# One transformer layer: two feed-forwards, a token mixer and cross-attention

A Trainium2 kernel in Tile, and a series of changes to it. Each change is traced through the code, then its result is given.

The kernel registers its work in a `Stream`: units, each with one weight load and a group of matmuls, and callbacks that run a given number of units later. While tracing unit u, `emit` first splits the weights of unit u + 2 (u + 1 below `FIRST`) into `F32R` high and low parts on the scalar and vector engines, and issues the load three units beyond each split. Matmuls accumulate in four PSUM tiles of tag `ps`; some feed-forward blocks use a seven-product scheme (`seven`) that holds all four. The residual lives in DRAM tiles `X` and passes through SBUF tiles of tag `sg`, while `xs` and `ys` hold the split activations. Data dependencies and slot releases order the engines, with a few explicit ordering edges added.

## The inputs

The reference program's inputs, by name, type and shape:

~~~text
x: float32 [1, 256, 2048]
mem: float32 [1, 256, 2048]
ffn1_norm: float32 [1, 2048]
ffn1_w_gate: float32 [1, 2048, 5632]
ffn1_w_up: float32 [1, 2048, 5632]
ffn1_w_down: float32 [1, 5632, 2048]
mix_norm: float32 [1, 2048]
w_in: float32 [1, 2048, 4112]
pool_w: float32 [1, 4, 256, 256]
pool_scale: float32 [1, 1024]
gla_w_a2: float32 [1, 16, 512]
gla_b_a: float32 [1, 512]
gla_head_norm: float32 [1, 1024]
w_out: float32 [1, 2048, 2048]
xattn_norm: float32 [1, 2048]
mem_norm: float32 [1, 2048]
xattn_w_q: float32 [1, 2048, 2048]
xattn_w_kv: float32 [1, 2048, 4096]
xattn_w_o: float32 [1, 2048, 2048]
ffn2_norm: float32 [1, 2048]
ffn2_w_gate: float32 [1, 2048, 5632]
ffn2_w_up: float32 [1, 2048, 5632]
ffn2_w_down: float32 [1, 5632, 2048]
final_norm: float32 [2048]
~~~

## The kernel

This version passes the check below. Parts that the changes do not touch are left out, as marked.

~~~python
from contextlib import ExitStack
import concourse.bass as bass
import concourse.tile as tile
from concourse import mybir
from concourse.masks import make_identity
F32 = mybir.dt.float32
F32R = mybir.dt.float32r
AF = mybir.ActivationFunctionType
ALU = mybir.AluOpType
AX = mybir.AxisListType
PSUM = bass.MemoryType.PSUM
P = 128
D = 2048
S = 256
M = 256
FF = 5632
KT = D // P
NB = 512
CH = 64
H = 4
DK = 128
DV = 256
EPS = 1e-6
XHD = D // H
WINDOWS = (2, 4, 8, 16)
PAD = 16
G_FFN1, G_MIX, G_X, G_MEM, G_FFN2, G_PS, G_HN, G_BA, G_END = 0, 16, 32, 48, 64, 80, 88, 96, 100
class Stream:
    AHEAD = 2
    RAW = 3
    FIRST = 4
    def __init__(self):
        self.items = []
        self.units = []
        self.pending = []
    def _flush(self):
        due = [f for n, f in self.pending if n <= 0]
        self.pending = [(n, f) for n, f in self.pending if n > 0]
        self.items += [(None, f) for f in due]
    def op(self, f, after=0):
        self.pending.append((after, f))
        self._flush()
    def unit(self, load, f, split=None, prepare=None):
        self.items.append((len(self.units), f))
        self.units.append((load, split, prepare))
        self.pending = [(n - 1, h) for n, h in self.pending]
        self._flush()
    def emit(self, load, prepare, split):
        done, w, late = -1, {}, []
        for u, f in self.items:
            if u is None:
                f()
                continue
            ahead = 1 if u < self.FIRST else self.AHEAD
            while done < min(u + ahead, len(self.units) - 1):
                done += 1
                while late:
                    late.pop(0)()
                if done + 1 < len(self.units):
                    prepare(done + 1, self.units[done + 1][2])
                w[done], rest = split(done, self.units[done][1])
                def finish(done=done, rest=rest):
                    if rest:
                        rest()
                    if done + self.RAW < len(self.units):
                        load(done + self.RAW)
                if rest:
                    late.append(finish)
                else:
                    finish()
            f(*w.pop(u))
def build(ctx, tc, I, out):
    nc = tc.nc
    st = Stream()
    head = ctx.enter_context(tc.tile_pool(name="head", bufs=1))
    main = ctx.enter_context(tc.tile_pool(name="main", bufs=1))
    wpool = ctx.enter_context(tc.tile_pool(name="wpool", bufs=1))
    const = ctx.enter_context(tc.tile_pool(name="const", bufs=1))
    tmp = ctx.enter_context(tc.tile_pool(name="tmp", bufs=1))
    psum = ctx.enter_context(tc.tile_pool(name="psum", bufs=4, space=PSUM))
    scope = {"stack": None}
    def open_scope(name):
        def f():
            scope["stack"] = ExitStack()
            scope["pool"] = scope["stack"].enter_context(
                tc.tile_pool(name=name, bufs=1, reuse_waits="tile")
            )
        return f
    def close_scope():
        scope["stack"].close()
        scope["stack"] = None
    def ptile(name):
        return psum.tile([P, 2, NB], F32, tag="ps", name=name)
    def four(ps):
        return ps.rearrange("p a (b c) -> p (a b) c", c=S)
    cnt = [0]
    def uid(s):
        cnt[0] += 1
        return f"{s}{cnt[0]}"
    def ctile():
        return scope["pool"].tile([P, 2, S], F32, tag="c", name=uid("c"), bufs=2)
    def ttile():
        return scope["pool"].tile([P, 2, S], F32, tag="t", name=uid("t"), bufs=3)
    LINE = 32
    def whole_lines(pool, shape, dt, tag, name, bufs=1):
        n = 1
        for s in shape[1:]:
            n *= s
        t = pool.tile([shape[0], -(-n // LINE) * LINE], dt, tag=tag, name=name, bufs=bufs)[:, :n]
        if len(shape) == 3:
            t = t.rearrange("p (a b) -> p a b", b=shape[2])
        elif len(shape) == 4:
            t = t.rearrange("p (a b c) -> p a b c", b=shape[2], c=shape[3])
        return t
    def ctl(name, shape):
        return whole_lines(const, shape, F32, name, name)
    ident = head.tile([P, P], F32, tag="ident", name="ident")
    make_identity(nc, ident)
    ones = const.tile([P, P], F32, tag="ones", name="ones")
    nc.vector.memset(ones, 1.0)
    invc = ctl("invc", [P, PAD])
    for t in range(PAD):
        nc.gpsimd.memset(invc[:, t : t + 1], 1.0 / (t + 1))
    gains = ctl("gains", [P, G_END])
    Rcol = ctl("Rcol", [P, 2])
    Rm = ctl("Rm", [P, 2])
    ss = ctl("ss", [P, 2, 8])
    sums = ctl("sums", [P, 2])
    chain = ctl("chain", [P, 2, 8])
    dram = ctx.enter_context(tc.tile_pool(name="dram", bufs=1, space=bass.MemoryType.DRAM))
    X = [dram.tile([S, 2 * NB], F32, tag=f"X{b}", name=f"X{b}") for b in range(2)]
    xs = main.tile([P, KT, 2, S], F32R, tag="xs", name="xs")
    ys = main.tile([P, KT, 2, S], F32R, tag="ys", name="ys")
    def gcol(i):
        return gains[:, i : i + 1]
    def bc(r, n=2):
        return r.unsqueeze(1).to_broadcast([P, n, r.shape[1]])
    def f32(ap):
        return ap.bitcast(F32)
    def rsqrt(dst, sums, n, w):
        v, r = chain[:, 0, :w], chain[:, 1, :w]
        nc.vector.tensor_scalar(
            out=v, in0=sums, scalar1=0.25 / n, scalar2=0.25 * EPS, op0=ALU.mult, op1=ALU.add
        )
        nc.scalar.activation(r, v, AF.Sqrt)
        nc.vector.reciprocal(out=dst, in_=r)
        if w == 1:
            nc.vector.tensor_scalar(
                out=v, in0=v, scalar1=dst, scalar2=r, op0=ALU.mult, op1=ALU.add
            )
        else:
            nc.vector.tensor_tensor(out=v, in0=v, in1=dst, op=ALU.mult)
            nc.vector.tensor_tensor(out=v, in0=v, in1=r, op=ALU.add)
        nc.vector.reciprocal(out=dst, in_=v)
    def diagonal(col):
        d = scope["pool"].tile([P, P], F32, tag="diag", name=uid("diag"), bufs=4)
        nc.vector.tensor_scalar_mul(d, ident, col)
        return d
    def spread(ps, t, d):
        nc.tensor.matmul(ps[:, t * P : (t + 1) * P], ones, d, start=True, stop=True)
    def split_scaled(dst, kt, src, scale):
        hi = nc.scalar.activation(dst[:, kt, 0, :], src, AF.Copy, scale=scale)
        nc.vector.scalar_tensor_tensor(
            out=dst[:, kt, 1, :], in0=src, scalar=scale, in1=f32(dst[:, kt, 0, :]),
            op0=ALU.mult, op1=ALU.subtract,
        )
        return hi
    def split(hi, lo, src):
        nc.scalar.copy(hi, src)
        nc.vector.tensor_tensor(out=lo, in0=src, in1=f32(hi), op=ALU.subtract)
    def split_pair(dst, kt, src):
        split(dst[:, kt : kt + 2, 0, :], dst[:, kt : kt + 2, 1, :], src)
    def row_squares(src, c):
        for h in range(2):
            j = tmp.tile([P, S], F32, tag="j", name=uid("j"), bufs=2)
            nc.scalar.activation(j, src[h], AF.Square, accum_out=ss[:, h, c : c + 1])
    diag, rows = {}, {}
    def finish_norm(n, spread_too=True):
        nc.vector.tensor_reduce(out=sums, in_=ss[:, :, :n], axis=AX.X, op=ALU.add)
        rsqrt(Rcol, sums, D, 2)
        if spread_too:
            diag["R"] = [diagonal(Rcol[:, t : t + 1]) for t in range(2)]
    def spread_norm():
        ps = ptile(uid("ps"))
        for t in range(2):
            spread(ps[:, 0, :], t, diag["R"][t])
        R = rows["R"] = scope["pool"].tile([P, S], F32, tag="R", name=uid("R"))
        nc.vector.tensor_copy(R, ps[:, 0, :S])
    def joined(ps, dst, scale=None):
        c = ctile()
        nc.scalar.copy(c, ps[:, :, S:])
        nc.vector.tensor_tensor(out=dst, in0=ps[:, :, :S], in1=c, op=ALU.add)
        if scale is not None:
            nc.vector.tensor_tensor(out=dst, in0=dst, in1=bc(scale), op=ALU.mult)
    def block_a(srcs, act, evict, delays=(0, 1)):
        n_k = 4 * len(srcs)
        held = {}
        def unit(gi):
            def fn(wh, wl):
                if gi == 0:
                    held["ps"] = [ptile(uid("pa")) for _ in range(2)]
                wh, wl = (w.rearrange("p (k n) -> p k n", n=NB) for w in (wh, wl))
                for kk in range(4):
                    k = 4 * gi + kk
                    last = k == n_k - 1
                    a = act[:, k]
                    for n in range(4):
                        ps = held["ps"][n // 2][:, n % 2, :]
                        cols = slice(n * P, (n + 1) * P)
                        parts = [(ps, wh[:, kk, cols], a.rearrange("p a b -> p (a b)")),
                                 (ps[:, S:], wl[:, kk, cols], a[:, 0, :])]
                        if last:
                            parts.reverse()
                        for i, (o, w, x) in enumerate(parts):
                            nc.tensor.matmul(
                                o, w, x, start=k == 0 and i == 0, stop=last and i == 1
                            )
            return fn
        for gi, src in enumerate(srcs):
            st.unit(src, unit(gi))
        for p in range(2):
            st.op(lambda p=p: evict(p, held["ps"][p]), delays[p])
    def products(ps, act, k, h, wh, wl, first, last):
        tok = slice(h * P, (h + 1) * P)
        parts = [(act[:, k, 0, tok], wh), (act[:, k, 0, tok], wl), (act[:, k, 1, tok], wh)]
        for i, (a, w) in enumerate(parts):
            nc.tensor.matmul(ps, a, w, start=first and i == 0, stop=last and i == 2)
    def block_t(srcs, act, evict, delays=(0, 0)):
        n_k = 2 * len(srcs)
        held = {}
        def unit(gi):
            def fn(wh, wl):
                if gi == 0:
                    held["ps"] = [ptile(uid("pt")) for _ in range(2)]
                wh, wl = (w.rearrange("p (k j n) -> p k j n", j=2, n=NB) for w in (wh, wl))
                for j in range(2):
                    for kk in range(2):
                        k = 2 * gi + kk
                        for h in range(2):
                            products(held["ps"][j][:, h, :], act, k, h, wh[:, kk, j], wl[:, kk, j],
                                     k == 0, k == n_k - 1)
            return fn
        for gi, src in enumerate(srcs):
            st.unit(src, unit(gi))
        for j in range(2):
            st.op(lambda j=j: evict(j, held["ps"][j]), delays[j])
    def part_sums(act, ext, i, g):
        t = scope["pool"].tile([P, 4 * NB], F32, tag="T", name=uid("T"))
        a = t[:, :NB].rearrange("p (k s) -> p k s", k=2)
        e = t[:, NB : 2 * NB].rearrange("p (n s) -> p n s", n=4)
        nc.vector.tensor_tensor(
            out=a, in0=f32(act[:, 2 * g : 2 * g + 2, 0, :]), in1=f32(act[:, 2 * g : 2 * g + 2, 1, :]),
            op=ALU.add,
        )
        a11, a21, a12, a22 = (a[:, k, h * P : (h + 1) * P] for k in range(2) for h in range(2))
        nc.vector.tensor_tensor(out=e[:, 3], in0=a11, in1=a21, op=ALU.subtract)
        nc.vector.tensor_tensor(out=e[:, 1], in0=a22, in1=a21, op=ALU.subtract)
        nc.vector.scalar_tensor_tensor(
            out=e[:, 2], in0=e[:, 1], scalar=-1.0, in1=a11, op0=ALU.mult, op1=ALU.subtract
        )
        nc.vector.tensor_tensor(out=e[:, 0], in0=a12, in1=e[:, 2], op=ALU.add)
        split(ext[:, i, 0], ext[:, i, 1], e)
    def add_weights(u, raw):
        t = scope["pool"].tile([P, 4 * NB], F32, tag="T", name=f"T{u}")
        w = raw.rearrange("p (b n) -> p b n", n=NB)
        v = t.rearrange("p (b n) -> p b n", n=NB)
        nc.vector.tensor_tensor(
            out=v[:, 0:2], in0=w[:, 1:3], in1=w[:, 0:1].to_broadcast([P, 2, NB]), op=ALU.add
        )
        nc.vector.tensor_tensor(out=v[:, 2], in0=v[:, 0], in1=w[:, 2], op=ALU.add)
        nc.vector.tensor_tensor(out=v[:, 3], in0=v[:, 2], in1=w[:, 3], op=ALU.add)
        return t
    def split_seven(u, raw, t):
        th, tl = (
            wpool.tile([P, 4 * NB], F32R, tag=n, name=f"{n}{u}", bufs=st.AHEAD + 1)
            for n in ("wh", "wl")
        )
        split(th, tl, t)
        parts = [x.rearrange("p (b n) -> p b n", n=NB) for x in (th, tl)]
        if True:
            r = [
                scope["pool"].tile([P, 3 * NB], F32R, tag=n, name=f"{n}{u}", bufs=2)
                for n in ("xh", "xl")
            ]
            split(*r, raw[:, NB:])
            parts.extend(x.rearrange("p (b n) -> p b n", n=NB) for x in r)
        return [parts], None
    def seven(banks, act, ext, i, g, first, later, weights):
        th, tl, rh, rl = weights
        k0, k1, lo, hi = 2 * g, 2 * g + 1, slice(0, P), slice(P, S)
        a11, a12, a22 = ([act[:, k, p, t] for p in range(2)] for k, t in ((k0, lo), (k1, lo), (k1, hi)))
        n4, n1, s2, s3 = ([ext[:, i, p, n] for p in range(2)] for n in range(4))
        table = {
            "P1": (a11, rh[:, 0], rl[:, 0]), "P3": (n4, rh[:, 1], rl[:, 1]),
            "P2": (a12, rh[:, 2], rl[:, 2]), "P5": (n1, th[:, 0], tl[:, 0]),
            "P7": (s3, th[:, 1], tl[:, 1]), "P6": (s2, th[:, 2], tl[:, 2]),
            "P4": (a22, th[:, 3], tl[:, 3]),
        }
        order = ("P1", "P7", "P5", "P6", "P2", "P3", "P4") if first else (
            "P1", "P2", "P3", "P7", "P5", "P6", "P4")
        for n in order:
            (a, b), wh, wl = table[n]
            for j, (x, w) in enumerate(((a, wh), (a, wl), (b, wh))):
                nc.tensor.matmul(
                    banks[n], x, w, start=first and j == 0,
                    stop=not later and n in ("P1", "P5", "P6", "P7") and j == 2,
                )
    def block_s(srcs, act, ext, pairs, evict, delays=(0, 0)):
        held, n = {}, len(srcs)
        def open_banks():
            a, b, c, d = (ptile(uid("pt")) for _ in range(4))
            held["ps"] = (d, c)
            held["parts"] = (a, b)
            held["banks"] = {
                "P1": a[:, 0], "P6": a[:, 1], "P7": b[:, 0], "P5": b[:, 1],
                "P2": c[:, 0], "P4": c[:, 1], "P3": d[:, 0],
            }
        def unit_s(g):
            def fn(weights):
                if g == pairs[0]:
                    open_banks()
                seven(held["banks"], act, ext, pairs.index(g), g, g == pairs[0], g != pairs[-1],
                      weights)
            return fn
# ... lines 325 to 334 left out
        def combine():
            e = held["e"] = scope["pool"].tile([P, 4, NB], F32, tag="sg", name=uid("sg"), bufs=2)
# ... lines 337 to 343 left out
        def join(j):
            e = held["e"][:, 0:2] if j else held["e"][:, 2:4]
            nc.vector.tensor_tensor(
                out=e, in0=held["ps"][j], in1=e, op=ALU.add if j else ALU.subtract
            )
            evict(j, e)
# ... lines 350 to 356 left out
        for j in (1, 0):
            st.op(lambda j=j: join(j), delays[j])
    def block_b(srcs, act, evict, delay=0):
        n_k = 4 * len(srcs)
        held = {}
        def unit(gi):
            def fn(wh, wl):
                if gi == 0:
                    held["ps"] = ptile(uid("pb"))
                wh, wl = (w.rearrange("p (k n) -> p k n", n=NB) for w in (wh, wl))
                for kk in range(4):
                    k = 4 * gi + kk
                    for h in range(2):
                        products(held["ps"][:, h, :], act, k, h, wh[:, kk], wl[:, kk],
                                 k == 0, k == n_k - 1)
            return fn
        for gi, src in enumerate(srcs):
            st.unit(src, unit(gi))
        st.op(lambda: evict(held["ps"]), delay)
    def wload(dst, w, k0, n, n0, cols=NB):
        nc.sync.dma_start(
            dst, w[k0 * P : (k0 + n) * P, n0 : n0 + cols].rearrange("(k p) n -> p k n", p=P)
        )
    def wblock(w, n0, k0=0, nk=KT):
        def src(k):
            return lambda raw: wload(raw.rearrange("p (k n) -> p k n", n=NB), w, k, 4, n0)
        return [src(k0 + k) for k in range(0, nk, 4)]
    loaded = []
    def wwide(w, n0, k0=0, nk=KT):
        def src(k):
            def load(raw):
                raw = raw.rearrange("p (k n) -> p k n", n=2 * NB)
                if len(loaded) < 3:
                    for kk in range(2):
                        parts = (0, NB) if not loaded else (0,)
                        for c in parts:
                            n = 2 * NB // len(parts)
                            wload(raw[:, kk : kk + 1, c : c + n], w, k + kk, 1, n0 + c, n)
                            next(first_loads, None)
                else:
                    wload(raw, w, k, 2, n0, 2 * NB)
                loaded.append(1)
            return load
        return [src(k0 + k) for k in range(0, nk, 2)]
    def wtwo(wa, wb, n0, k0=0, nk=KT):
        def src(k):
            def load(raw):
                raw = raw.rearrange("p (k j n) -> p k j n", j=2, n=NB)
                for j, w in enumerate((wa, wb)):
                    wload(raw[:, :, j, :], w, k, 2, n0)
            return load
        return [src(k0 + k) for k in range(0, nk, 2)]
    def gain_columns(names, queue):
        t = rows["gain"] = scope["pool"].tile([P, P], F32, tag="gain", name=uid("gain"), bufs=2)
        nc.vector.memset(t, 0.0)
        for name, at, n in names:
            queue.dma_start(t[at : at + n, :], I[name].rearrange("o (k p) -> (o k) p", p=P))
    def turn_gains(lo, hi):
        ps = ptile(uid("pgain"))
        nc.tensor.transpose(ps[:, 0, :P], rows["gain"], ident)
        nc.vector.tensor_copy(gains[:, lo:hi], ps[:, 0, lo:hi])
    xrows = {}
    def x_tile(b):
        xrows[b] = scope["pool"].tile([P, 2, 2 * NB], F32, tag="sg", name=uid("x"), bufs=2)
        return xrows[b]
    def load_x(c):
        b = c // 4
        if c % 4 == 0:
            x_tile(b)
        at = (c % 4) * S
        nc.sync.dma_start(
            xrows[b][:, :, at : at + S],
            I["x"][0].rearrange("(h p) d -> p h d", p=P)[:, :, c * S : (c + 1) * S],
        )
    def first_load_order():
        for c in range(1, 8):
            load_x(c)
            yield
    first_loads = first_load_order()
    def x_cols(c, n):
        b = c // (2 * NB)
        return xrows[b][:, :, c - b * 2 * NB : c - b * 2 * NB + n]
    def x_chunk(c):
        v = ptile(uid("px"))[:, 0, :].rearrange("p (a b) -> p a b", a=2)
        k = 2 * c
        for j in range(2):
            for h in range(2):
                nc.tensor.transpose(
                    v[:, j, h * P : (h + 1) * P], x_cols((k + j) * P, P)[:, h], ident
                )
        for j in range(2):
            rows["hi", c] = split_scaled(xs, k + j, v[:, j, :], gcol(G_FFN1 + k + j))
    def x_squares(c):
        with tc.issue_after(rows["hi", c].ins):
            row_squares([x_cols(c * S, S)[:, h] for h in range(2)], c)
    def more_gains():
        gain_columns(
            [("mix_norm", G_MIX, 16), ("xattn_norm", G_X, 16), ("mem_norm", G_MEM, 16),
             ("ffn2_norm", G_FFN2, 16), ("pool_scale", G_PS, 8), ("gla_head_norm", G_HN, 8),
             ("gla_b_a", G_BA, 4)], nc.sync,
        )
    def fetch_x(b, src=None):
        t = x_tile(b)
        for h in range(2):
            rows_h = slice(h * P, (h + 1) * P)
            nc.sync.dma_start(
                t[:, h], X[b][rows_h, :] if src is None else src[rows_h, b * 2 * NB : (b + 1) * 2 * NB]
            )
    def store_x(b):
        for h in range(2):
            nc.sync.dma_start(X[b][h * P : (h + 1) * P, :], xrows[b][:, h])
    def residual(scale, b):
        def evict(j, ps):
            x = x_cols((2 * b + j) * NB, NB)
            nc.vector.scalar_tensor_tensor(
                out=x, in0=ps, scalar=scale, in1=x, op0=ALU.mult, op1=ALU.add
            )
            if j:
                store_x(b)
        return evict
    def fold(c, gain):
        v = four(ptile(uid("px")))
        x = x_cols(c * NB, NB)
        for j in range(4):
            for h in range(2):
                nc.tensor.transpose(
                    v[:, j, h * P : (h + 1) * P], x[:, h, j * P : (j + 1) * P], ident
                )
        for j in range(4):
            split_scaled(xs, 4 * c + j, v[:, j, :], gcol(gain + 4 * c + j))
        for h in range(2):
            q = tmp.tile([P, NB], F32, tag="j", name=uid("j"), bufs=2)
            nc.scalar.activation(q, x[:, h], AF.Square, accum_out=ss[:, h, c : c + 1])
    def into_x(w, act, scale, gain=None, k0=0, nk=KT, spread_too=True, src=None):
        for b in range(2):
            st.op(lambda b=b: fetch_x(b, src), 2)
            block_t(wwide(w, b * 2 * NB, k0, nk), act, residual(scale, b))
            if gain is not None:
                for j in range(2):
                    st.op(lambda c=2 * b + j: fold(c, gain), 1)
        if gain is not None:
            st.op(lambda: finish_norm(4, spread_too), 2)
            if spread_too:
                st.op(spread_norm, 3)
    FF_PARTS = ((0, 4), (4, 4), (8, 3))
    PAIRS = (0, 2, 4)
    def pair_sums(g, delay):
        def f():
            if g == PAIRS[0]:
                rows["xe"] = scope["pool"].tile(
                    [P, len(PAIRS), 2, 4, P], F32R, tag="xe", name=uid("xe")
                )
            part_sums(xs, rows["xe"], PAIRS.index(g), g)
        st.op(f, delay)
    class Ext:
        def __getitem__(self, i):
            return rows["xe"][i]
    def ffn(wg, wu, wd, down):
        gate = {}
        def hidden():
            e = scope["pool"].tile([P, 4, NB], F32, tag="sg", name=uid("sg"), bufs=2)
            return {0: e[:, 2:4], 1: e[:, 0:2]}
        def ev_gate(j, c, fresh):
            if fresh and fresh == 1 + j:
                gate["new"] = hidden()
            g = gate["new"][j] if fresh else c
            gate[j] = g
            for h in range(2):
                nc.scalar.activation(g[:, h, :], c[:, h, :], AF.Silu, scale=Rcol[:, h : h + 1])
        def ev_up(j, c):
            g = gate[j]
            for h in range(2):
                nc.vector.scalar_tensor_tensor(
                    out=g[:, h, :], in0=c[:, h, :], scalar=Rcol[:, h : h + 1], in1=g[:, h, :],
                    op0=ALU.mult, op1=ALU.mult,
                )
        def turn(g, k):
            v = four(ptile(uid("ph")))
            for i in range(4):
                for h in range(2):
                    nc.tensor.transpose(
                        v[:, i, h * P : (h + 1) * P], g[:, h, i * P : (i + 1) * P], ident
                    )
            split(ys[:, k : k + 4, 0, :], ys[:, k : k + 4, 1, :], v)
        for lo, n in FF_PARTS:
            for b in range(0, n - 1, 2):
                n0 = (lo + b) * NB
                if lo == b == 0:
                    block_t(wwide(wg, n0), xs, lambda j, ps: ev_gate(j, ps, 1))
                else:
                    block_s(wwide(wg, n0), xs, Ext(), PAIRS, lambda j, c: ev_gate(j, c, 0))
                block_s(wwide(wu, n0), xs, Ext(), PAIRS, ev_up)
                held = {}
                st.op(lambda held=held: held.update(gate))
                wait = PAIRS[-1] + 2 if b + 2 < n - 1 else 1
                for j in range(2):
                    st.op(lambda j=j, b=b, held=held: turn(held[j], 4 * (b + j)), wait)
            if n % 2:
                def both(j, ps):
                    if j:
                        ev_up(0, ps)
                    else:
                        ev_gate(0, ps, 1)
                block_t(wtwo(wg, wu, (lo + n - 1) * NB), xs, both)
                st.op(lambda n=n: turn(gate[0], 4 * (n - 1)), 1)
            down(wd, 4 * lo, 4 * n, lo + n == FF // NB)
    st.op(lambda: turn_gains(0, G_MIX))
    for c in range(8):
        st.op(lambda c=c: x_chunk(c), c - 1)
    for c in range(8):
        st.op(lambda c=c: x_squares(c), 6)
    st.op(lambda: finish_norm(8, False), 7)
    st.op(more_gains, 8)
    st.op(lambda: turn_gains(G_MIX, G_END), 22)
    def down_first(wd, k0, nk, last):
        into_x(wd, ys, 0.5, G_MIX if last else None, k0, nk, src=None if k0 else I["x"][0])
    for g in PAIRS:
        pair_sums(g, 5)
    ffn(I["ffn1_w_gate"][0], I["ffn1_w_up"][0], I["ffn1_w_down"][0], down_first)
    st.op(close_scope, 1)
    st.op(open_scope("s_mix"), 1)
    w_in = I["w_in"][0]
    mix = {}
    def mt(name, shape, tag=None, bufs=1):
        t = whole_lines(scope["pool"], shape, F32, tag or name, uid(name), bufs)
        mix[name] = t
        return t
    def mixer_constants():
        keep = mt("keep", [P, S])
        nc.gpsimd.memset(keep, 1.0)
        for c in range(S // CH):
            nc.gpsimd.memset(keep[:, c * CH : c * CH + 1], 0.0)
        wa2 = mt("wa2", [32, H * DK])
        for i in range(2):
            nc.sync.dma_start(wa2[16 * i : 16 * i + 16, :], I["gla_w_a2"][0])
    st.op(mixer_constants, 2)
    def m4():
        return scope["pool"].tile([P, 2 * 2 * (S + PAD)], F32, tag="m4", name=uid("m4"), bufs=3)
    def as_pad(t):
        return t[:, : 2 * (S + PAD)].rearrange("p (a b) -> p a b", a=2)
    def as_four(t):
        return t[:, : 4 * S].rearrange("p (a b) -> p a b", a=4)
    def ev_pool(b):
        def evict(p, ps):
            g = 2 * b + p
            w = WINDOWS[g]
            u, s0, s1 = (as_pad(m4()) for _ in range(3))
            L = S + PAD
            nc.gpsimd.memset(u[:, :, :PAD], 0.0)
            joined(ps, u[:, :, PAD:], rows["R"])
            src, dst, other, n = u, s0, s1, 1
            while n < w:
                lo = 2 * n - 1
                nc.vector.tensor_tensor(
                    out=dst[:, :, lo:L], in0=src[:, :, lo:L], in1=src[:, :, lo - n : L - n], op=ALU.add
                )
                src, dst, other, n = dst, other, dst, 2 * n
            nc.vector.scalar_tensor_tensor(
                out=src[:, :, PAD : PAD + w - 1], in0=src[:, :, PAD : PAD + w - 1], scalar=float(w),
                in1=bc(invc[:, : w - 1]), op0=ALU.mult, op1=ALU.mult,
            )
            nc.vector.scalar_tensor_tensor(
                out=src[:, :, PAD:], in0=src[:, :, PAD:], scalar=1.0 / w, in1=u[:, :, PAD:],
                op0=ALU.mult, op1=ALU.subtract,
            )
            split_pair(ys, 8 + 2 * g, src[:, :, PAD:])
        return evict
    def load_pool(raw):
        nc.sync.dma_start(
            raw.rearrange("p (g t d) -> p g t d", g=4, t=2),
            I["pool_w"][0].rearrange("g (t p) d -> p g t d", p=P),
        )
# ... lines 629 to 640 left out
    def pool_out(g):
        for dt in range(2):
            split_scaled(ys, 2 * g + dt, mix["pp", g][:, dt, :S], gcol(G_PS + 2 * g + dt))
    def load_a(raw):
        nc.sync.dma_start(
            raw[:, : KT * 16].rearrange("p (k c) -> p k c", c=16),
            w_in[:, 8 * NB :].rearrange("(k p) c -> p k c", p=P),
        )
    def split_a(w, raw):
        src = raw[:, : KT * 16].rearrange("p (k c) -> p k c", c=16)
        v = w.rearrange("p (k c) -> p k c", c=P)
        nc.vector.tensor_scalar_mul(v, bc(ident, KT), 0.0)
        split(v[:, :, 0:16], v[:, :, 16:32], src)
    def a_unit(w):
        ps = mix["pa"] = ptile(uid("pa"))
        w = w.rearrange("p (k c) -> p k c", c=P)
        for k in range(KT):
            nc.tensor.matmul(
                ps[:, 0, :], w[:, k, :], xs[:, k].rearrange("p a b -> p (a b)"),
                start=k == 0, stop=k == KT - 1,
            )
    def ev_a():
        ps = mix["pa"]
        c = ctile()
        t = mt("aT", [32, S])
        nc.scalar.copy(c[:32, 0, :], ps[:32, 0, S:])
        nc.vector.tensor_tensor(out=t, in0=ps[:32, 0, :S], in1=c[:32, 0, :], op=ALU.add)
        nc.vector.tensor_tensor(out=t, in0=t, in1=rows["R"][:32, :], op=ALU.mult)
    def decay():
# ... lines 670 to 689 left out
        E = mt("E", [P, 4 * 4])
# ... lines 691 to 700 left out
        F = mt("F", [P, 3, 4])
# ... lines 702 to 712 left out
    def ev_k(p, ps):
        if p == 0:
            mt("k", [P, H, S])
        k = mix["k"][:, 2 * p : 2 * p + 2, :]
        joined(ps, k)
        nc.vector.tensor_tensor(out=k, in0=k, in1=mix["e"][:, 2 * p : 2 * p + 2, :], op=ALU.mult)
# ... lines 719 to 729 left out
        def evict(ps):
            if b == 0:
                mt("v", [P, 2, 2 * NB])
                s = mt("ST", [P, 2, S])
                nc.gpsimd.memset(s[64:128, 0, 0:CH], 0.0)
                nc.gpsimd.memset(s[64:128, 1, 2 * CH : 3 * CH], 0.0)
            for h in range(2):
                nc.scalar.activation(
                    mix["v"][:, h, b * NB : (b + 1) * NB], ps[:, h, :], AF.Copy, scale=Rcol[:, h : h + 1]
                )
        return evict
    def scores(h):
# ... lines 742 to 744 left out
        QD = m4()
# ... lines 746 to 782 left out
    def head_squares(h):
        sq = mix["osq", h]
        nc.vector.tensor_tensor(out=sq[:, 0, :], in0=sq[:, 0, :], in1=sq[:, 1, :], op=ALU.add)
# ... lines 786 to 797 left out
    def head_scale(b):
        ps = ptile(uid("ps"))
        for i in range(4):
            spread(ps[:, i // 2, :], i % 2, mix["diag"][i])
        for i in range(2):
            oz = mix["oz", b][:, 2 * i : 2 * i + 2, :]
            nc.vector.tensor_tensor(out=oz, in0=oz, in1=bc(ps[:, i, :S]), op=ALU.mult)
    def ev_g(b):
        def evict(p, ps):
            h = 2 * b + p
            t = ttile()
            joined(ps, t, rows["R"])
            nc.scalar.activation(t, t, AF.Silu)
            for vt in range(2):
                nc.vector.scalar_tensor_tensor(
                    out=t[:, vt, :], in0=mix["oz", b][:, 2 * p + vt, :], scalar=gcol(G_HN + 2 * h + vt),
                    in1=t[:, vt, :], op0=ALU.mult, op1=ALU.mult,
                )
            split_pair(ys, 8 + 2 * h, t)
# ... lines 817 to 830 left out
    xa = {}
    def xt(name, shape, dt=F32, tag=None, bufs=1):
        t = whole_lines(scope["pool"], shape, dt, tag or name, uid(name), bufs)
        xa[name] = t
        return t
    def mem_in():
        for h in range(2):
            t = xt(f"mem{h}", [P, D], tag="kv", bufs=2)
            nc.sync.dma_start(t, I["mem"][0, h * P : (h + 1) * P, :])
    def mem_norm():
        for c in range(8):
            row_squares([xa[f"mem{h}"][:, c * S : (c + 1) * S] for h in range(2)], c)
        nc.vector.tensor_reduce(out=sums, in_=ss, axis=AX.X, op=ALU.add)
        rsqrt(Rm, sums, D, 2)
        for h in range(2):
            nc.vector.tensor_scalar_mul(xa[f"mem{h}"], xa[f"mem{h}"], Rm[:, h : h + 1])
# ... lines 847 to 860 left out
    def ev_Q(h):
        def evict(p, ps):
            t = ttile()
            joined(ps, t, rows["R"])
            split_pair(ys, 4 * h + 2 * p, t)
        return evict
    def ev_K(p, ps):
        if p == 0:
            xt("K", [P, 4, 2, M], F32R, tag="kv", bufs=2)
        t = ttile()
        joined(ps, t)
        split_pair(xa["K"], 2 * p, t)
    def ev_V(ps):
        V = xt("V", [P, 2, 2, XHD], F32R, tag="kv", bufs=2)
        split(V[:, :, 0, :], V[:, :, 1, :], ps)
# ... lines 876 to 898 left out
    def probs(h):
# ... lines 900 to 905 left out
        PT = xt("PT", [P, 2, 2, S], F32R)
        split(PT[:, :, 0, :], PT[:, :, 1, :], ps[:, :, :S])
    def values(h):
        for p in range(2):
            ps = ptile(uid("pv"))
            for d in range(2):
                col = slice((2 * p + d) * P, (2 * p + d + 1) * P)
                parts = [(m, a, b) for m in range(2) for a, b in ((0, 0), (0, 1), (1, 0))]
                for i, (m, a, b) in enumerate(parts):
                    nc.tensor.matmul(
                        ps[:, d, :S], xa["V"][:, m, a, col], xa["PT"][:, m, b, :],
                        start=i == 0, stop=i == 5,
                    )
            split_pair(ys, 4 * h + 2 * p, ps[:, :, :S])
    for h in range(H):
        if h == H - 1:
# ... lines 922 to 924 left out
    for h in range(H):
# ... lines 926 to 929 left out
        st.op(lambda h=h: values(h), 1)
    into_x(w_o, ys, 1.0, G_FFN2, spread_too=False)
    st.op(close_scope, 1)
    st.op(open_scope("s_ffn2"), 1)
    fin = {}
    def last_gain():
        fin["gB"] = scope["pool"].tile([P, D], F32, tag="T", name="gB")
        nc.sync.dma_start(fin["gB"], I["final_norm"].partition_broadcast(P))
    def down_last(wd, k0, nk, last):
        if last:
            down_end(wd, k0, nk)
        else:
            into_x(wd, ys, 0.5, None, k0, nk)
    def down_end(wd, k0, nk):
        acc_ps, kept = {}, []
        def mm(b, k, h, wh, wl):
            wh, wl = (w.rearrange("p (k j n) -> p k j n", j=2, n=NB) for w in (wh, wl))
            for j in range(2):
                nb = 2 * b + j
                if nb not in acc_ps:
                    acc_ps[nb] = ptile(uid("pe"))
                for kk in range(2):
                    products(acc_ps[nb][:, h, :], ys, k + kk, h, wh[:, kk, j], wl[:, kk, j],
                             k + kk == 0, k + kk == nk - 1)
                if k == nk - 2:
                    end_evict(nb, h)
        def unit(b, k):
            def fn(wh, wl):
                for h in range(2):
                    mm(b, k, h, wh, wl)
            return fn
        def end_unit(b):
            def fn(wh, wl):
                kept.append((wh, wl))
                mm(b, nk - 2, 0, wh, wl)
            return fn
        def end_evict(nb, h):
            cols = slice(nb * NB, (nb + 1) * NB)
            if h == 0:
                t = scope["pool"].tile([P, 3 * NB], F32, tag=("xh", "xl")[nb % 2], name=uid("O"), bufs=2)
                fin[nb] = t[:, : 2 * NB].rearrange("p (h n) -> p h n", h=2)
            xn, o = x_cols(nb * NB, NB)[:, h], fin[nb][:, h]
            nc.vector.scalar_tensor_tensor(
                out=xn, in0=acc_ps[nb][:, h, :], scalar=0.5, in1=xn, op0=ALU.mult, op1=ALU.add
            )
            nc.scalar.activation(o, xn, AF.Square, accum_out=ss[:, h, nb : nb + 1])
            if nb < 3 or h == 0:
                nc.gpsimd.tensor_tensor(out=o, in0=xn, in1=fin["gB"][:, cols], op=ALU.mult)
        def row_factor(h):
            nc.vector.tensor_reduce(out=sums[:, h : h + 1], in_=ss[:, h, :4], axis=AX.X, op=ALU.add)
            rsqrt(Rcol[:, h : h + 1], sums[:, h : h + 1], D, 1)
        def finish(h, c, engine=None):
            cols = slice(c * NB, (c + 1) * NB)
            x, o, r = fin[c][:, h], x_cols(c * NB, NB)[:, h], Rcol[:, h : h + 1]
            if h == 1 and c == 3:
                nc.vector.scalar_tensor_tensor(
                    out=o, in0=o, scalar=r, in1=fin["gB"][:, cols], op0=ALU.mult, op1=ALU.mult
                )
            elif engine is nc.scalar:
                nc.scalar.activation(o, x, AF.Copy, scale=r)
            else:
                nc.vector.tensor_scalar_mul(o, x, r)
            nc.sync.dma_start(out[0, h * P : (h + 1) * P, cols], o)
        def second_half():
            row_factor(0)
            finish(0, 0, nc.scalar)
            finish(0, 3)
            mm(0, nk - 2, 1, *kept[0])
            finish(0, 1, nc.scalar)
            finish(0, 2)
            mm(1, nk - 2, 1, *kept[1])
            row_factor(1)
            for c in range(4):
                finish(1, c, nc.scalar if c == 1 else None)
        def ready_sqrt():
            tc.keep_in_program_order(nc.scalar.activation(sums, Rcol, AF.Sqrt))
        st.op(ready_sqrt, 8)
        st.op(last_gain, 2)
        for b in range(2):
            st.op(lambda b=b: fetch_x(b), 1 + 2 * b)
        for b in range(2):
            for i, src in enumerate(wwide(wd, b * 2 * NB, k0, nk - 2)):
                st.unit(src, unit(b, 2 * i))
        for b in range(2):
            st.unit(wwide(wd, b * 2 * NB, k0 + nk - 2, 2)[0], end_unit(b))
        st.op(second_half)
    for n, g in enumerate(PAIRS):
        pair_sums(g, 3 + n)
    ffn(I["ffn2_w_gate"][0], I["ffn2_w_up"][0], I["ffn2_w_down"][0], down_last)
    st.op(close_scope)
    raws, summed = {}, {}
    def prepare(u, f):
        if f:
            summed[u] = f(u, raws[u])
    def load(u):
        raws[u] = wpool.tile([P, 4 * NB], F32, tag="raw", name=f"raw{u}", bufs=st.RAW)
        st.units[u][0](raws[u])
    def split_unit(u, own):
        raw = raws.pop(u)
        if own is split_seven:
            return split_seven(u, raw, summed.pop(u))
        parts = [
            wpool.tile([P, 4 * NB], F32R, tag=t, name=f"{t}{u}", bufs=st.AHEAD + 1)
            for t in (("wh",) if own else ("wh", "wl"))
        ]
        if own:
            own(parts[0], raw)
            return parts, None
        hi, lo = parts
        step = {0: NB, 1: 2 * NB, 2: 2 * NB}.get(u, 4 * NB)
        for c in range(0, 4 * NB, step):
            part = slice(c, c + step)
            split(hi[:, part], lo[:, part], raw[:, part])
        return (hi, lo), None
    open_scope("s_ffn1")()
    load_x(0)
    gain_columns([("ffn1_norm", G_FFN1, 16)], nc.scalar)
    for u in range(st.RAW):
        load(u)
    st.emit(load, prepare, split_unit)
_INS = ['x', 'mem', 'ffn1_norm', 'ffn1_w_gate', 'ffn1_w_up', 'ffn1_w_down', 'mix_norm', 'w_in',
        'pool_w', 'pool_scale', 'gla_w_a2', 'gla_b_a', 'gla_head_norm', 'w_out', 'xattn_norm',
        'mem_norm', 'xattn_w_q', 'xattn_w_kv', 'xattn_w_o', 'ffn2_norm', 'ffn2_w_gate',
        'ffn2_w_up', 'ffn2_w_down', 'final_norm']
_OUT = (1, S, D)
def program(shapes):
    import concourse.bacc as _bacc
    nc = _bacc.Bacc("TRN2", target_bir_lowering=False, num_devices=1)
    args = {
        name: nc.dram_tensor(f"in_{name}", shapes[name], F32, kind="ExternalInput").ap()
        for name in _INS
    }
    out = nc.dram_tensor("out", _OUT, F32, kind="ExternalOutput").ap()
    with tile.TileContext(nc, schedule_with_timeline_sim=True) as tc, ExitStack() as ctx:
        build(ctx, tc, args, out)
    return nc
def kernel(**inputs):
    import numpy as _np
    from concourse.bass_utils import run_bass_kernel_spmd as _run
    arrays = {f"in_{name}": _np.ascontiguousarray(inputs[name]) for name in _INS}
    nc = program({name: arrays[f"in_{name}"].shape for name in _INS})
    r = _run(nc, [arrays], core_ids=[0])
    return r.results[0]["out"]
~~~

## The check

Each version is built for the chip and then run in the instruction-level simulator with its race detector on. The run must end, and the outputs must be finite and agree with the reference within bounds. A version can fail by a data race (a PSUM bank conflict among them), a semaphore race, a deadlock, NaN or inf, wrong values, a read of memory that it has not written, or a refusal by the build. The simulator fills memory that was never written with NaN and refuses most reads of bytes that still belong to an earlier tile. Tile gives a tile its slot at its first write; tiles of one tag take their slots in the order in which the code first writes them, while other ready work may be reordered; a deadlock over slots is found when the kernel is built.

## Change 1, to the kernel above

This one passes the check and is taken as given; a later change starts from it.

~~~diff
--- before.py
+++ after.py
@@ -69,8 +69,24 @@
                 else:
                     finish()
             f(*w.pop(u))
+class Ordered:
+    def __init__(self, tc, engine):
+        self.tc, self.engine = tc, engine
+    def __getattr__(self, name):
+        f = getattr(self.engine, name)
+        def call(*args, **kw):
+            return self.tc.keep_in_program_order(f(*args, **kw))
+        return call
+class Engines:
+    def __init__(self, tc):
+        self.nc, self.ordered = tc.nc, False
+        self.pinned = {n: Ordered(tc, getattr(tc.nc, n)) for n in ("vector", "scalar")}
+    def __getattr__(self, name):
+        if name in ("vector", "scalar") and self.ordered:
+            return self.pinned[name]
+        return getattr(self.nc, name)
 def build(ctx, tc, I, out):
-    nc = tc.nc
+    nc = Engines(tc)
     st = Stream()
     head = ctx.enter_context(tc.tile_pool(name="head", bufs=1))
     main = ctx.enter_context(tc.tile_pool(name="main", bufs=1))
@@ -115,7 +131,7 @@
     def ctl(name, shape):
         return whole_lines(const, shape, F32, name, name)
     ident = head.tile([P, P], F32, tag="ident", name="ident")
-    make_identity(nc, ident)
+    make_identity(tc.nc, ident)
     ones = const.tile([P, P], F32, tag="ones", name="ones")
     nc.vector.memset(ones, 1.0)
     invc = ctl("invc", [P, PAD])
@@ -511,8 +527,13 @@
     class Ext:
         def __getitem__(self, i):
             return rows["xe"][i]
+    def ordered(on):
+        def f():
+            nc.ordered = on
+        return f
     def ffn(wg, wu, wd, down):
         gate = {}
+        st.op(ordered(True), 8)
         def hidden():
             e = scope["pool"].tile([P, 4, NB], F32, tag="sg", name=uid("sg"), bufs=2)
             return {0: e[:, 2:4], 1: e[:, 0:2]}
@@ -573,6 +594,7 @@
     for g in PAIRS:
         pair_sums(g, 5)
     ffn(I["ffn1_w_gate"][0], I["ffn1_w_up"][0], I["ffn1_w_down"][0], down_first)
+    st.op(ordered(False))
     st.op(close_scope, 1)
     st.op(open_scope("s_mix"), 1)
     w_in = I["w_in"][0]
@@ -937,6 +959,7 @@
         nc.sync.dma_start(fin["gB"], I["final_norm"].partition_broadcast(P))
     def down_last(wd, k0, nk, last):
         if last:
+            st.op(ordered(False), 2)
             down_end(wd, k0, nk)
         else:
             into_x(wd, ys, 0.5, None, k0, nk)
~~~

## Change 2, on top of change 1

~~~diff
--- before.py
+++ after.py
@@ -588,7 +588,7 @@
         st.op(lambda c=c: x_squares(c), 6)
     st.op(lambda: finish_norm(8, False), 7)
     st.op(more_gains, 8)
-    st.op(lambda: turn_gains(G_MIX, G_END), 22)
+    st.op(lambda: turn_gains(G_MIX, G_END), 20)
     def down_first(wd, k0, nk, last):
         into_x(wd, ys, 0.5, G_MIX if last else None, k0, nk, src=None if k0 else I["x"][0])
     for g in PAIRS:
~~~

The change moves the second `turn_gains` from 22 units after its registration to 20, inside the stretch where vector and scalar instructions keep program order. Two things are to be checked: whether the rows loaded by `more_gains` are turned into `gains` before their first reader, and whether the PSUM slot for `pgain` can be released without a vector or scalar instruction traced after `turn_gains`' copy.

`more_gains` has delay 8, so its DMAs are traced after unit 7; the second `turn_gains` is now traced after unit 19. The first reader of those columns is `fold` with `G_MIX`, which only the last `down_first` registers, beyond unit 119. Load, turn and read keep that order, so the first place holds.

`psum` has `bufs=4`. Blocks of eight `wwide` sources fill units 0 to 15, so the gate `block_s` of `b = 2` starts at unit 16, and `seven` there writes `a, b, c, d`: four slots. Accumulation in `a` and `b` ends at `pairs[-1]`, unit 20; `join` reads `c` and `d` after the block. The Trainium skill's PSUM page bars GpSimd and DMA from PSUM, so only vector and scalar instructions traced after unit 19 can empty these banks.

`ordered(True)` has run since unit 7, so the vector instructions among these follow the `gains` copy, itself a vector instruction: `join` for `c` and `d`, and the adds of `combine`, whose body is left out, for `a` and `b`. The copy waits for the transpose, the transpose for a slot, the slot for a read behind the copy. None of the four comes free: deadlock.

Verdict: it deadlocks.

Result: the version deadlocked.

~~~text
DeadlockException: Deadlock detected!
Tile pgain46_965 (needed by I-966, InstMatmult from kernel.py::432) is waiting for a slot of tag 'ps' of pool 'psum' (bufs=4); all of that tag's slots are held by pt42_845, pt43_846, pt44_847, pt45_848.
Tile raw25_972 (needed by I-973, InstDMACopy from kernel.py::393) is waiting for a slot of tag 'raw' of pool 'wpool' (bufs=3); all of that tag's slots are held by raw22_878, raw23_912, raw24_939.
If the tiles on a line above must be live at the same time, raise bufs= for their tag or give some of them another tag.
  line 1093, in kernel: nc = program({name: arrays[f"in_{name}"].shape for name in _INS})
  line 1086, in program: with tile.TileContext(nc, schedule_with_timeline_sim=True) as tc, ExitStack() as ctx:
~~~

## Change 3, to the kernel above

~~~diff
--- before.py
+++ after.py
@@ -165,6 +165,18 @@
             op0=ALU.mult, op1=ALU.subtract,
         )
         return hi
+    latest = {}
+    def in_turn(engine, f):
+        if engine in latest:
+            with tc.issue_after(latest[engine].ins):
+                latest[engine] = f()
+        else:
+            latest[engine] = f()
+    def split_weights(hi, lo, src):
+        in_turn("scalar", lambda: nc.scalar.copy(hi, src))
+        in_turn("vector", lambda: nc.vector.tensor_tensor(
+            out=lo, in0=src, in1=f32(hi), op=ALU.subtract
+        ))
     def split(hi, lo, src):
         nc.scalar.copy(hi, src)
         nc.vector.tensor_tensor(out=lo, in0=src, in1=f32(hi), op=ALU.subtract)
@@ -275,15 +287,13 @@
             wpool.tile([P, 4 * NB], F32R, tag=n, name=f"{n}{u}", bufs=st.AHEAD + 1)
             for n in ("wh", "wl")
         )
-        split(th, tl, t)
-        parts = [x.rearrange("p (b n) -> p b n", n=NB) for x in (th, tl)]
-        if True:
-            r = [
-                scope["pool"].tile([P, 3 * NB], F32R, tag=n, name=f"{n}{u}", bufs=2)
-                for n in ("xh", "xl")
-            ]
-            split(*r, raw[:, NB:])
-            parts.extend(x.rearrange("p (b n) -> p b n", n=NB) for x in r)
+        r = [
+            scope["pool"].tile([P, 3 * NB], F32R, tag=n, name=f"{n}{u}", bufs=2)
+            for n in ("xh", "xl")
+        ]
+        split_weights(*r, raw[:, NB:])
+        split_weights(th, tl, t)
+        parts = [x.rearrange("p (b n) -> p b n", n=NB) for x in (th, tl, *r)]
         return [parts], None
     def seven(banks, act, ext, i, g, first, later, weights):
         th, tl, rh, rl = weights
@@ -1006,8 +1016,6 @@
         st.op(ready_sqrt, 8)
         st.op(last_gain, 2)
         for b in range(2):
-            st.op(lambda b=b: fetch_x(b), 1 + 2 * b)
-        for b in range(2):
             for i, src in enumerate(wwide(wd, b * 2 * NB, k0, nk - 2)):
                 st.unit(src, unit(b, 2 * i))
         for b in range(2):
~~~

The change chains the splits in `split_seven` per engine with `issue_after`, splits `raw` before `t`, and removes the `fetch_x` calls from `down_end`. Two things are to be checked: whether the `in_turn` chain agrees with the slot order of `xh`, `xl`, `wh` and `wl`, and whether the `xrows` tiles that `end_evict` reads are still live and hold the current residual.

Each `in_turn` edge points from a split to one traced earlier on the same engine. When unit u + 2 is split, the 3-slot tags `wh` and `wl` take the slot of unit u − 1 or an earlier one, already traced. `xh` and `xl` have 2 slots, and with `PAIRS = (0, 2, 4)` two pairs back is at least four units back. The chain agrees with the slot order.

`end_evict` reads `x_cols`, that is `xrows[b]`. With the two calls gone, the last `x_tile` calls are those of the second part's `into_x`. `residual` updated these tiles in place, so their values are current. They must now live until `end_evict` and `finish`, and they fill both slots of `sg` (`bufs=2`).

The third part, `(8, 3)`, opens with `block_s`, whose `combine` writes `e`, a third `sg` tile. Its slot needs an `x` tile released; that release needs `end_evict`; `end_evict` needs `acc_ps`, summed from `ys`; `turn` fills `ys` from the gate, and the gate is `e` itself, since `ev_gate(j, c, 0)` sets `g` to `c`. The circle closes and the build deadlocks.

Verdict: it deadlocks.

Result: the version deadlocked.

~~~text
DeadlockException: Deadlock detected!
Tile sg444_13289 (needed by I-13290, InstTensorCopy from kernel.py::348) is waiting for a slot of tag 'sg' of pool 's_ffn2' (bufs=2); all of that tag's slots are held by x436_12684, x439_12933.
Tile pt445_13412 (needed by I-13416, InstMatmult from kernel.py::314) is waiting for a slot of tag 'ps' of pool 'psum' (bufs=4); all of that tag's slots are held by pt440_13142, pt441_13143, pt442_13144, pt443_13145.
Tile raw356_13445 (needed by I-13446, InstDMACopy from kernel.py::387) is waiting for a slot of tag 'raw' of pool 'wpool' (bufs=3); all of that tag's slots are held by raw353_13336, raw354_13370, raw355_13410.
[cut]
~~~

## Change 4, to the kernel above

~~~diff
--- before.py
+++ after.py
@@ -165,6 +165,18 @@
             op0=ALU.mult, op1=ALU.subtract,
         )
         return hi
+    latest = {}
+    def in_turn(engine, f):
+        if engine in latest:
+            with tc.issue_after(latest[engine].ins):
+                latest[engine] = f()
+        else:
+            latest[engine] = f()
+    def split_weights(hi, lo, src):
+        in_turn("scalar", lambda: nc.scalar.copy(hi, src))
+        in_turn("vector", lambda: nc.vector.tensor_tensor(
+            out=lo, in0=src, in1=f32(hi), op=ALU.subtract
+        ))
     def split(hi, lo, src):
         nc.scalar.copy(hi, src)
         nc.vector.tensor_tensor(out=lo, in0=src, in1=f32(hi), op=ALU.subtract)
@@ -275,15 +287,13 @@
             wpool.tile([P, 4 * NB], F32R, tag=n, name=f"{n}{u}", bufs=st.AHEAD + 1)
             for n in ("wh", "wl")
         )
-        split(th, tl, t)
-        parts = [x.rearrange("p (b n) -> p b n", n=NB) for x in (th, tl)]
-        if True:
-            r = [
-                scope["pool"].tile([P, 3 * NB], F32R, tag=n, name=f"{n}{u}", bufs=2)
-                for n in ("xh", "xl")
-            ]
-            split(*r, raw[:, NB:])
-            parts.extend(x.rearrange("p (b n) -> p b n", n=NB) for x in r)
+        r = [
+            scope["pool"].tile([P, 3 * NB], F32R, tag=n, name=f"{n}{u}", bufs=2)
+            for n in ("xh", "xl")
+        ]
+        split_weights(*r, raw[:, NB:])
+        split_weights(th, tl, t)
+        parts = [x.rearrange("p (b n) -> p b n", n=NB) for x in (th, tl, *r)]
         return [parts], None
     def seven(banks, act, ext, i, g, first, later, weights):
         th, tl, rh, rl = weights
@@ -1039,7 +1049,7 @@
         step = {0: NB, 1: 2 * NB, 2: 2 * NB}.get(u, 4 * NB)
         for c in range(0, 4 * NB, step):
             part = slice(c, c + step)
-            split(hi[:, part], lo[:, part], raw[:, part])
+            split_weights(hi[:, part], lo[:, part], raw[:, part])
         return (hi, lo), None
     open_scope("s_ffn1")()
     load_x(0)
~~~

The change chains the weight splits, in `split_seven` and in `split_unit`, per engine with `issue_after`, and splits `raw` before `t`. Two things are to be checked: whether no split in the `in_turn` chain waits for a `wh`, `wl`, `xh` or `xl` slot whose release needs a later split, and whether `raw` and `T` are each released only after their reordered reads.

At unit u, `emit` traces the split of unit u + 2 (u + 1 below `FIRST`) before the matmuls of unit u. `wh` and `wl` have `st.AHEAD + 1` = 3 slots, so that split reuses the slot of unit u − 1 or an earlier one, whose matmuls are already traced and read only earlier splits. `xh` and `xl` have 2 slots; with `PAIRS = (0, 2, 4)` two pairs back is at least four units back, unit u − 2 or before. Every `in_turn` edge also points to a split traced earlier, so no split waits for a later one.

`xh` and `xl` come from `raw[:, NB:]`, `th` and `tl` from `t`, so swapping them changes no input. `add_weights` reads `raw` before both. `rest` is `None`, so `load(done + self.RAW)` is traced after the split, and the slot is released only after all accesses to `raw`. `T` has one slot: the next pair's `add_weights` is traced after this `split_seven`. `part_sums` ends after each `ffn`'s fifth unit, and the first `add_weights` is prepared at its sixth.

Verdict: it passes the check.

Result: the version passed the check.
